# A change to a kernel

A Trainium2 kernel in Tile. Each change is traced through the code before it is run; then its result is given, and at the end why.

## The inputs

From the reference program:

~~~python
D_MODEL = 1024
BATCH = 1
SEQ = 2048
DEPTH = 1
CTX_LEN = 256
GRID_W = 64
RET_W = D_MODEL // 2
RET_HEADS = 4
RET_HEAD_DIM = RET_W // RET_HEADS
FOURIER_W = D_MODEL - RET_W
FOURIER_GROUPS = 4
FOURIER_GROUP_DIM = FOURIER_W // FOURIER_GROUPS
MIX_W = RET_W + FOURIER_W
IN_W = 4 * RET_W + FOURIER_W
D_FF = ((8 * D_MODEL // 3 + 127) // 128) * 128
CONV_WIDTH = 3
CHUNK = 128
ROPE_BASE = 10000.0
NORM_EPS = 1e-6
N_MOD = 6
kernel_name = "hybrid_retention_fourier_convffn_dit"
_drawn_inputs = setup_inputs
def setup_inputs(seed: int = 0) -> dict:
    key = jax.random.key(seed)
    ks = jax.random.split(key, 20)
    nrm = lambda k, shape, s: jax.random.normal(k, shape, jnp.float32) * s
    base = 1.0 - 2.0 ** (-5.0 - jnp.arange(RET_HEADS, dtype=jnp.float32))
    logit = jnp.log(base / (1.0 - base))
    return {
        "x": nrm(ks[0], (BATCH, SEQ, D_MODEL), 1.0),
        "c": nrm(ks[1], (BATCH, D_MODEL), 1.0),
        "ctx": nrm(ks[2], (BATCH, CTX_LEN, D_MODEL), 1.0),
        "c_ctx": nrm(ks[3], (D_MODEL,), 1.0),
        "w_ada": nrm(ks[4], (DEPTH, D_MODEL, N_MOD * D_MODEL), D_MODEL ** -0.5),
        "b_ada": nrm(ks[5], (DEPTH, N_MOD * D_MODEL), 0.02),
        "g_mix_pre": 1.0 + nrm(ks[6], (DEPTH, D_MODEL), 0.05),
        "g_mix_post": 1.0 + nrm(ks[7], (DEPTH, D_MODEL), 0.05),
        "g_ffn_pre": 1.0 + nrm(ks[8], (DEPTH, D_MODEL), 0.05),
        "g_ffn_post": 1.0 + nrm(ks[9], (DEPTH, D_MODEL), 0.05),
        "w_in": nrm(ks[10], (DEPTH, D_MODEL, IN_W), D_MODEL ** -0.5),
        "ret_decay_fwd": logit[None] + nrm(ks[11], (DEPTH, RET_HEADS), 0.1),
        "ret_decay_bwd": logit[None] + nrm(ks[12], (DEPTH, RET_HEADS), 0.1),
        "w_out": nrm(ks[13], (DEPTH, MIX_W, D_MODEL), MIX_W ** -0.5),
        "w_up": nrm(ks[14], (DEPTH, D_MODEL, 2 * D_FF), D_MODEL ** -0.5),
        "conv_w": nrm(ks[15], (DEPTH, CONV_WIDTH, 2 * D_FF), CONV_WIDTH ** -0.5),
        "conv_b": nrm(ks[16], (DEPTH, 2 * D_FF), 0.02),
        "w_down": nrm(ks[17], (DEPTH, D_FF, D_MODEL), D_FF ** -0.5),
    }
def setup_inputs(seed=0):
    import zlib
    import numpy as np
    out = dict(_drawn_inputs(seed))
    spreads = {}
    factors = {'conv_b': 5.375}
    for name, (base, spread) in spreads.items():
        noise = np.random.default_rng([zlib.crc32(name.encode()), seed]).standard_normal(out[name].shape)
        drawn = base * np.exp(spread * noise) if base else spread * noise
        out[name] = __import__('jax').numpy.asarray(drawn.astype(out[name].dtype))
    for name, factor in factors.items():
        out[name] = (out[name] * factor).astype(out[name].dtype)
    return out
~~~

## The kernel

This version passes the check below. Parts that the changes do not touch are left out, as marked.

~~~python
import math
from contextlib import ExitStack
import numpy as np
import concourse.bass as bass
import concourse.tile as tile
from concourse import mybir
from concourse.masks import make_identity
F32 = mybir.dt.float32
F32R = mybir.dt.float32r
AF = mybir.ActivationFunctionType
ALU = mybir.AluOpType
P = 128
NT = 2048
D = 1024
KT = 8
NB = 4
TB = 512
H = 4
DFF = 2816
NJ = 22
EPS = 1e-6
KS = 128.0 ** -0.5
NPAGE = 38
QL1 = 0.5
KSTEP, QSTEP, ZSTEP = 4, 2, 5
NLATE = 2
AHEAD = 3
NADA = 4
ZADA = 12; NADA = 6;ZADA=12
PSUM = bass.MemoryType.PSUM
DRAM = bass.MemoryType.DRAM
def kern(tc, A, out):
    nc = tc.nc
    with ExitStack() as es:
        def pool(stack, name, bufs=1):
            return stack.enter_context(tc.tile_pool(name=name, bufs=bufs, reuse_waits="tile"))
        cp = pool(es, "const")
        bigp = pool(es, "big", NPAGE)
        psp = es.enter_context(tc.tile_pool(name="ps", bufs=6, space=PSUM))
        dp = es.enter_context(tc.tile_pool(name="scr", bufs=1, space=DRAM))
        def page(shape, dtype, name):
            return bigp.tile(shape, dtype, tag="big", name=name)
        def pst(shape, name):
            return psp.tile(shape, F32, tag="ps", name=name)
        def pmt(shape, name):
            return psp.tile(shape, F32, tag="pm", name=name, bufs=2)
        def cst(shape, name, p=cp):
            return p.tile(shape, F32, tag=name, name=name)
        def split(hi, lo, src):
            nc.scalar.copy(hi, src)
            nc.vector.tensor_tensor(lo, src, hi.bitcast(F32), op=ALU.subtract)
        def mm(ps, l, r, start, stop):
            nc.tensor.matmul(ps, l, r, start=start, stop=stop)
        def mm3(ps, lhi, llo, rhi, rlo, start, stop):
            nc.tensor.matmul(ps, lhi, rhi, start=start, stop=False)
            nc.tensor.matmul(ps, lhi, rlo, start=False, stop=False)
            nc.tensor.matmul(ps, llo, rhi, start=False, stop=stop)
        cc = cst([P, KT, 2], "cc")
        nc.sync.dma_start(cc, A["cc"])
# ... lines 60 to 72 left out
        HP = [[None] * NB for _ in range(KT)]
        vscr = [dp.tile([H, P, 4, P], F32, tag=f"vscr{b}", name=f"vscr{b}") for b in range(NB)]
        rscr = [[dp.tile([P, TB], F32, tag=f"rscr{h}_{b}", name=f"rscr{h}_{b}") for b in range(NB)] for h in range(H)]
        x2scr = [[dp.tile([P, TB], F32, tag=f"x2_{k}_{b}", name=f"x2_{k}_{b}") for b in range(NB)] for k in range(KT)]
        sini = dp.tile([P, 2, H, P], F32, tag="sini", name="sini")
        wfs = dp.tile([P, KT, 516], F32, tag="wfs", name="wfs")
        fscr = [dp.tile([P, KT, TB], F32, tag=f"fscr{ty}", name=f"fscr{ty}") for ty in range(4)]
        wdec = dp.tile([8 * P], F32, tag="wdec", name="wdec")
        def rpow(o, src, n, scale, p):
            t = p.tile([P, 8], F32, tag="rp", name="rp", bufs=2)
            nc.vector.tensor_scalar(t[:, 0:n], src, scale, EPS, ALU.mult, ALU.add)
            nc.gpsimd.tensor_tensor(o, t[:, 0:n], mhalf[:, 0:n], op=ALU.pow)
        def bcast_row(tmp, rp, rc, n, name, tag="rr"):
            dg = tmp([P, n, P], "dg")
            nc.vector.tensor_tensor(dg, ident.unsqueeze(1).to_broadcast([P, n, P]),
                                    rc.unsqueeze(2).to_broadcast([P, n, P]), op=ALU.mult)
            pb = pmt([P, n * P], "pb")
            mm(pb, ones, dg.rearrange("p a b -> p (a b)"), True, True)
            rr = rp.tile([P, n * P], F32, tag=tag, name="rr_" + name)
            nc.scalar.copy(rr, pb)
            return rr
        def sq_add(tmp, acc, src, first):
            if first:
                nc.scalar.activation(acc, src, AF.Square)
            else:
                s = tmp(list(src.shape), "sq")
                nc.scalar.activation(s, src, AF.Square)
                nc.gpsimd.tensor_tensor(acc, acc, s, op=ALU.add)
        def sum_cols(acc, o, n, p):
            pc = pmt([P, 4], "pc")
            for i in range(n):
                mm(pc[:, i:i + 1], acc[:, i * P:(i + 1) * P], ones[:, 0:1], True, True)
            rpow(o, pc[:, 0:n], n, 1.0 / D, p)
        def hpages(tmp, src, rrow, acol, bcol, hi, lo):
            t = tmp(list(rrow.shape), "hp")
            nc.vector.scalar_tensor_tensor(t, src, acol, rrow, ALU.mult, ALU.mult)
            nc.scalar.activation(hi, t, AF.Identity, bias=bcol)
            nc.vector.scalar_tensor_tensor(lo, t, bcol, hi.bitcast(F32), ALU.add, ALU.subtract)
# ... lines 111 to 113 left out
        def small(shape, name):
            return pa.tile(shape, F32, tag=name, name=name, bufs=2)
        def strip_loader(p, nsp):
            def load_strip(src, name):
                raw = p.tile([P, KT, P], F32, tag="sr", name="sr_" + name, bufs=1)
                nc.sync.dma_start(raw, src)
                sp = p.tile([P, 2, KT, P], F32R, tag="sp", name="sp_" + name, bufs=nsp)
                split(sp[:, 0], sp[:, 1], raw)
                return sp
            return load_strip
        def strip_gen(ps, sp, rhs):
            for kt in range(KT):
                rh, rl = rhs(kt)
                mm3(ps, sp[:, 0, kt, :], sp[:, 1, kt, :], rh, rl, kt == 0, kt == KT - 1)
                yield 0.65
        with ExitStack() as e1:
            pv = pool(e1, "pv")
            def t2(shape, name):
                return pv.tile(shape, F32, tag="xt", name=name, bufs=12)
            def tq(shape, name):
                return pv.tile(shape, F32, tag="tq", name=name, bufs=3)
            def tv(shape, name):
                return pv.tile(shape, F32, tag="vt", name=name, bufs=2)
# ... lines 137 to 159 left out
            def ecol(k, h):
                return EXT[:, 4 * k + h:4 * k + h + 1]
# ... lines 162 to 169 left out
            def ada_load(nq):
                ws = []
                for k in range(4):
                    w = page([P, 2, TB], F32, f"wada{nq}_{k}")
                    nc.sync.dma_start(w, A["wadaA"][nq, k])
                    ws += [w[:, 0], w[:, 1]]
                return ws
            def ada_sum(ws):
                av = pv.tile([P, 2, TB], F32, tag="wv", name="av", bufs=2)
                for kt in range(KT):
                    for i in range(2):
                        if kt == 0:
                            nc.vector.tensor_scalar(av[:, i], ws[kt], cs[:, kt, i:i + 1], None, ALU.mult)
                        else:
                            nc.vector.scalar_tensor_tensor(av[:, i], ws[kt], cs[:, kt, i:i + 1], av[:, i], ALU.mult, ALU.add)
                return [(sel[:, i, :], av[:, i]) for i in range(2)]
            def ada_cols(nq, prods):
                pr = pst([32, TB], "pada")
                for k, (l, r) in enumerate(prods):
                    mm(pr, l, r, k == 0, k == len(prods) - 1)
                rw = tv([32, TB], f"rows{nq}")
                nc.scalar.copy(rw, pr)
                for nb in range(4):
                    mm(pad[:, 4 * nq + nb, :], rw[:, nb * P:(nb + 1) * P], ident[0:32, 0:2], True, True)
            cw32 = [cs32[:, kt, :] for kt in range(KT)]
            av3 = ada_sum(ada_load(3))
# ... lines 196 to 206 left out
            acc = pv.tile([P, TB], F32, tag="acc", name="acc")
# ... lines 208 to 222 left out
            for k in range(4):
                w = page([P, 2, TB], F32, f"wvr{k}")
                nc.sync.dma_start(w, A["w_v"][2 * k:2 * k + 2].rearrange("k p t -> p k t"))
                wvr.append(w)
            av1 = ada_sum(w1)
            rcc = small([P, 4], "rc")
# ... lines 229 to 231 left out
            WV = []
            for kt in range(KT):
                w = page([P, 2, TB], F32R, f"wv{kt}") if kt < 6 else \
                    pv.tile([P, 2, TB], F32R, tag="wv", name=f"wv{kt}", bufs=2)
                src = wvr[kt // 2][:, kt % 2, :]
                nc.scalar.copy(w[:, 0], src)
                nc.vector.tensor_tensor(w[:, 1], src, w[:, 0].bitcast(F32), op=ALU.subtract)
                WV.append(w)
            ada_cols(1, av1)
            nc.vector.tensor_tensor(modA, pad, bada[:, 0:16].unsqueeze(2).to_broadcast([P, 16, 2]), op=ALU.add)
            nc.vector.scalar_tensor_tensor(a1, modA[:, 8:16, :], 1.0, gs[:, 0, :].unsqueeze(2).to_broadcast([P, KT, 2]), ALU.add, ALU.mult)
            hc = []
            for kt in range(KT):
                if kt % 2 == 0:
                    pg = page([P, 2, 2, 256], F32R, f"hc{kt}")
                hpages(tq, cx[kt], rrc, a1[:, kt, 1:2], modA[:, kt, 1:2], pg[:, kt % 2, 0], pg[:, kt % 2, 1])
                hc.append(pg[:, kt % 2])
            def v_product(hp, ch, name, vtile):
                ps = pst([P, TB], "psv")
                for kt in range(KT):
                    hh = hp(kt)
                    mm3(ps, hh[:, 0, ch * P:(ch + 1) * P], hh[:, 1, ch * P:(ch + 1) * P],
                        WV[kt][:, 0], WV[kt][:, 1], kt == 0, kt == KT - 1)
                vt = vtile([P, TB], name)
                nc.scalar.copy(vt, ps)
                return vt
            def x_squares(b):
                xs = []
                acc = pv.tile([P, TB], F32, tag="acc", name="acc")
                for kt in range(KT):
                    xt = t2([P, TB], "xt")
                    nc.sync.dma_start(xt, A["xT"][kt, :, b * TB:(b + 1) * TB])
                    sq_add(tq, acc, xt, kt == 0)
                    xs.append(xt)
                return xs, acc
            def x_rows(acc, b):
                rc = small([P, 4], "rc")
                sum_cols(acc, rc, 4, pa)
                return bcast_row(tq, pv, rc, 4, f"x{b}", "rrx")
            xs, xacc = x_squares(0)
            wkr = []
            for k in range(4):
                w = page([P, 2, TB], F32, f"wkr{k}")
                nc.sync.dma_start(w, A["w_kr"][2 * k:2 * k + 2].rearrange("k p t -> p k t"))
                wkr.append(w)
            def ctx_product(ch, Wt):
                ps = pst([P, TB], "psc")
                for kt in range(KT):
                    hh = hc[kt]
                    mm3(ps, hh[:, 0, ch * P:(ch + 1) * P], hh[:, 1, ch * P:(ch + 1) * P],
                        Wt[kt][:, 0], Wt[kt][:, 1], kt == 0, kt == KT - 1)
                return ps
# ... lines 284 to 287 left out
            WK = []
            for kt in range(KT):
# ... lines 290 to 292 left out
                (nc.gpsimd if kt % 2 else nc.vector).tensor_tensor(w[:, 1], src, w[:, 0].bitcast(F32), op=ALU.subtract)
                WK.append(w)
            kz = [page([P, 2, TB], F32, f"kz{d}") for d in range(2)]
            for ch in range(2):
# ... lines 297 to 317 left out
            for b in range(NB):
# ... lines 319 to 324 left out
                for ch in range(4):
                    if ch == 3 and b + 1 < NB:
                        rr = x_rows(xacc, b + 1)
                    vt = v_product(lambda kt: HP[kt][b], ch, "vt", tv)
                    nc.sync.dma_start(vscr[b][:, :, ch, :].rearrange("h m e -> m h e"),
                                      vt.rearrange("m (h e) -> m h e", h=H))
        def ada_gen(hcs, wtile, atile):
            def load(hc, k):
                w = wtile([P, 2, 256], "ada")
                nc.sync.dma_start(w, A["wadaB"][hc, :, 2 * k:2 * k + 2, :])
                return w
# ... lines 336 to 338 left out
            for i, (hc, k) in enumerate(todo):
# ... lines 340 to 352 left out
                if k == 3:
                    pc = pmt([P, 2], "pcol")
                    for n in range(2):
                        mm(pc[:, n:n + 1], acc[:, n * P:(n + 1) * P], ones[:, 0:1], True, True)
                    nc.vector.tensor_tensor(modB[:, 2 * hc:2 * hc + 2], pc, bada[:, 16 + 2 * hc:18 + 2 * hc], op=ALU.add)
                    yield
        pA = pool(ph1, "pA")
        def tg(p, tag, bufs):
            return lambda shape, name: p.tile(shape, F32, tag=tag, name=name, bufs=bufs)
        tvb, tqq, tc_ = tg(pA, "vb", 2), tg(pA, "qq", 6), tg(pA, "cc", 3)
        e5 = pA.tile([P, 2, KT], F32R, tag="e5", name="e5")
        with ExitStack() as e1:
# ... lines 365 to 367 left out
            def hrhs(b):
                return lambda kt: (HP[kt][b][:, 0], HP[kt][b][:, 1])
            def rope(ps, dst, b):
                def rw(i):
                    return rpt[:, i, 8 * b:8 * b + 8].unsqueeze(2).to_broadcast([P, 8, 64])
                def cl(i):
                    return rpt[:, i, 32:96].unsqueeze(1).to_broadcast([P, 8, 64])
                def v3(t):
                    return t.rearrange("p (r w) -> p r w", w=64)
# ... lines 377 to 384 left out
            def v_load(h, b):
                vb = tvb([P, 4, P], "vb")
                nc.sync.dma_start(vb, vscr[b][h])
                return vb
            wrt = pb.tile([P, 130], F32, tag="wrt", name="wrt")
            nc.sync.dma_start(wrt[:, 0:129], A["chtab"])
            def wf_prep(g):
                raw = pb.tile([P, KT, P], F32, tag="sr", name=f"wft{g}")
                nc.sync.dma_start(raw, A["w_fT"][g].rearrange("c (d k) -> c d k", d=KT))
                for d0 in range(0, KT, 3):
                    nd = min(3, KT - d0)
                    ps = pst([P, 3, 129], "pswf")
                    for i in range(nd):
                        mm(ps[:, i, :], raw[:, d0 + i, :], wrt[:, 0:129], True, True)
                    t = tc_([P, 3, 129], "wfo")
                    nc.scalar.copy(t[:, 0:nd], ps[:, 0:nd])
# ... lines 401 to 405 left out
            def k_strip(o, b):
                if b == 0:
                    o.kTp, o.SP = [], []
                    o.spk = load_strip(A["w_k"][o.h], f"k{o.h}")
                if b % 2 == 0:
                    o.kTp.append(page([P, 1024], F32, f"kT{o.h}_{b}"))
                if b == 1:
                    o.spq = load_strip(A["w_q"][o.h], f"q{o.h}")
                ps = pst([P, TB], "psk")
                yield from strip_gen(ps, o.spk, hrhs(b))
                rope(ps, o.kT(b), b)
            def k_core(o, b):
                h = o.h
                if b == 0:
                    o.SP.append(page([P, 4, 2, P], F32, f"S{h}_0"))
                    nc.sync.dma_start(o.S(0, 0), sini[:, 0, h, :])
                    o.xi = pA.tile([P, P], F32, tag="xi", name="xi")
                    r0 = wdec[2 * h * P:(2 * h + 1) * P]
                    nc.sync.dma_start(o.xi, bass.AP(tensor=r0.tensor, offset=r0.offset, ap=[[1, P], [1, P]]))
                if b < 3:
                    o.SP.append(page([P, 4, 2, P], F32, f"S{h}_{b + 1}"))
                if b == 2:
                    nc.sync.dma_start(o.S(15, 1), sini[:, 1, h, :])
# ... lines 429 to 437 left out
                for i2 in range(2):
                    pk = pst([P, 2, 2, P], "pkv")
                    for q in range(2):
                        i = 2 * i2 + q
                        n = 4 * b + i
                        if n < 15:
                            mm(pk[:, q, 0], kzf[:, i], vb[:, i], True, True)
                        if n > 0:
                            mm(pk[:, q, 1], kzb[:, i], vb[:, i], True, True)
                    for q in range(2):
                        n = 4 * b + 2 * i2 + q
# ... lines 449 to 466 left out
            def q_core(o, b):
# ... lines 468 to 473 left out
                for i in range(4):
                    mm(sc[:, i], o.kT(b)[:, i * P:(i + 1) * P], qT[:, i], True, True)
                sT = tc_([P, 4, P], "sT")
                nc.vector.tensor_tensor(sT, sc, o.xi[:, ::-1].unsqueeze(1).to_broadcast([P, 4, P]), op=ALU.mult)
                vb = v_load(h, b)
                pd_ = [pst([P, 4, P], "psd") for d in range(2)]
                for d in range(2):
                    for i in range(4):
                        mm(pd_[d][:, i], qT[:, i], o.S(4 * b + i, d), True, True)
                oc = tc_([P, 4, P], "oc")
                nc.scalar.activation(oc, pd_[0], AF.Copy, scale=ecol(2, h))
# ... lines 485 to 487 left out
                for i in range(4):
                    mm(po[:, i], sT[:, i], vb[:, i], True, True)
                nc.vector.tensor_tensor(oc, po, oc, op=ALU.add)
                ss = small([P, 4], "ss")
# ... lines 492 to 506 left out
            def fold_gen():
                def tt(o_, a_, b_, op):
                    tc.keep_in_program_order(nc.vector.tensor_tensor(o_, a_, b_, op=op))
                for kt in range(KT):
                    hp = [HP[kt][b].bitcast(F32) for b in range(NB)]
                    for pair, (i, j) in enumerate(((0, 3), (2, 1))):
                        t = pA.tile([P, 2, TB], F32, tag="fd", name=f"fd{pair}_{kt}")
# ... lines 514 to 537 left out
            FO = [[None] * KT for _ in range(4)]
            def fold_load(ty):
                for i in range(4):
                    raw = pA.tile([P, 2, TB], F32, tag="fd", name=f"fr{ty}_{i}") if i % 2 == 0 else \
                        pb.tile([P, 2, TB], F32, tag="sr", name=f"fr{ty}_{i}")
                    nc.sync.dma_start(raw, fscr[ty][:, 2 * i:2 * i + 2])
                    if i:
                        yield
                    hi, lo = (page([P, 2, TB], F32R, f"fo{ty}_{i}") for _ in range(2))
                    split(hi, lo, raw)
                    for q in range(2):
                        FO[ty][2 * i + q] = hi[:, q], lo[:, q]
                yield
# ... lines 551 to 558 left out
            clk, busy = 0.0, []
            def run_cores(everything=False):
                nonlocal clk
                while busy and (everything or busy[0][1] <= clk):
                    step = next(busy[0][0], None)
                    if step is None:
                        busy.pop(0)
                    else:
                        clk += step[0]
                        busy[0][1] = clk + step[1]
            folds, npiece, bg = fold_gen(), 0, []
            def side():
                yield from folds
                yield from ada_gen(range(0, NADA), tvb, tc_)
            bg = side()
            loads = iter(())
            for sf, cf, o, b in units:
                last = o.h == H - 1 and sf is q_strip
                if last and b == 3:
                    for _ in folds:
                        pass
                if last and b < 3:
                    loads = fold_load(2 - b)
                for i, dur in enumerate(sf(o, b)):
# ... lines 583 to 585 left out
                    if npiece % (KSTEP if sf is k_strip else QSTEP) == 0:
                        next(bg, None)
                    if i % 4 == 1:
                        next(loads, None)
                for _ in loads:
                    pass
                late = last and b < NLATE
                busy.append([cf(o, b), 1e9 if late else clk + (5.0 if sf is k_strip else 0.5)])
            while busy and busy[0][1] < 1e8:
                run_cores(len(busy) > NLATE)
            for _ in bg:
                pass
            W = {}
            def load_w(n0, n, tile_):
                W[n0] = []
                for i in range(2):
                    raw = pA.tile([P, 4, n], F32, tag="fd", name=f"wfr{n0}_{i}") if i == 0 else \
                        pb.tile([P, 4, n], F32, tag="sr", name=f"wfr{n0}_{i}")
                    nc.sync.dma_start(raw, wfs[:, 4 * i:4 * i + 4, n0:n0 + n])
                    q = 0
                    while q < 4:
                        w, m = tile_(4 * i + q)
                        split(w[:, :, 0], w[:, :, 1], raw[:, q:q + m])
                        W[n0] += [w[:, j] for j in range(m)]
                        q += m
            def late_cores(n):
                for _ in range(n):
                    while busy:
                        if next(busy[0][0], None) is not None:
                            break
                        busy.pop(0)
            late_cores(1)
            load_w(0, 260, lambda kt: (pb.tile([P, 4, 2, 260], F32R, tag="sp", name=f"wf0_{kt}", bufs=2), 4))
            late_cores(99)
            loads = fold_load(3)
            FT = [[None, None] for _ in range(KT)]
            zrow = tsw([P, 384], "zrow")
            nc.gpsimd.memset(zrow, 0.0)
            Z = [[None] * 4 for _ in range(4)]
            zada = ada_gen(range(NADA, ZADA), tvb, tc_)
            for part in range(2):
                re = part == 0
                nw = 260 if re else 256
                if not re:
                    load_w(260, 256, lambda kt: (pA.tile([P, 1, 2, 256], F32R, tag="qq", name=f"wf2_{kt}", bufs=6), 1)
# ... lines 631 to 636 left out
                    def load_tab(ty):
                        tabs[ty] = []
                        for i in range(2):
                            t = page([P, 2, TB], F32, f"tab{ty}_{i}")
                            nc.sync.dma_start(t, A["ptab"][ty, :, 2 * i:2 * i + 2, :])
                            tabs[ty].append(t)
                    load_tab(0)
                    WPM = [[[None, None] for _ in range(2)] for _ in range(2)]
                    wn = page([P, D], F32R, "wn")
                    def prep_w():
                        for nh in range(2):
                            for k in range(2):
                                r = pb.tile([P, 2, TB], F32, tag="sr", name="w12r")
                                nc.sync.dma_start(r[:, 0], A["w_o1"][:, k, nh * TB:(nh + 1) * TB])
                                nc.sync.dma_start(r[:, 1], A["w_o2"][:, k, nh * TB:(nh + 1) * TB])
                                t = pA.tile([P, 2, TB], F32, tag="fd", name="wpm")
# ... lines 653 to 672 left out
                def zprod(ty, lt):
                    ps = pst([P, nw], "psz")
                    for kt in range(KT):
                        mm3(ps, FO[ty][kt][0][:, lt * P:(lt + 1) * P], FO[ty][kt][1][:, lt * P:(lt + 1) * P],
                            Wp[kt][:, 0], Wp[kt][:, 1], kt == 0, kt == KT - 1)
                    return ps
                for lt in range(4):
                    p1, p3 = zprod(2 * part, lt), zprod(2 * part + 1, lt)
                    next(loads if re else prep, None)
                    for _ in range(ZSTEP):
                        next(zada, None)
                    s3 = tc_([P, nw], "s3")
                    nc.scalar.copy(s3, p3)
# ... lines 686 to 709 left out
            AB = [[None] * 3 for _ in range(4)]
            a5 = []
            for ty in range(4):
# ... lines 713 to 715 left out
                for mt in range(3 if ty < 2 else 2):
                    ps = pst([P, TB], "psab")
                    for lt in range(4):
                        mm(ps, Z[ty][lt][:, mt * P:(mt + 1) * P], tb[lt // 2][:, lt % 2, :], lt == 0, lt == 3 and ty > 0)
                    if ty == 0:
                        mm(ps, zrow[:, mt * P:(mt + 1) * P], talt[:, 0:TB], False, True)
                    if mt < 2:
                        pg = page([P, 2, TB], F32R, f"ab{ty}_{mt}")
# ... lines 724 to 729 left out
                    if ty == 0:
                        p5 = pmt([P, 2], "ps5")
                        for lt in range(4):
                            mm(p5, Z[0][lt][:, mt * P:(mt + 1) * P], tpar, lt == 0, False)
                        mm(p5, zrow[:, mt * P:(mt + 1) * P], talt[:, TB:TB + 2], False, True)
                        t5 = cp.tile([P, 2, 2], F32R, tag=f"a5_{mt}", name=f"a5_{mt}")
                        if mt < 2:
                            split(t5[:, 0], t5[:, 1], p5)
                        else:
                            nc.scalar.copy(t5[:, 0], p5)
                            nc.vector.tensor_tensor(t5[32:64, 0], p5[32:64], t5[32:64, 0].bitcast(F32), op=ALU.subtract)
                        a5.append(t5)
        ph1.close()
        G1 = cst([P, KT], "G1")
        nc.vector.tensor_tensor(G1, modB[:, 0:8], gs[:, 1, :], op=ALU.mult)
        a2 = cst([P, KT], "a2")
        nc.vector.scalar_tensor_tensor(a2, modB[:, 16:24], 1.0, gs[:, 2, :], ALU.add, ALU.mult)
        G2 = cst([P, KT], "G2")
        H2 = [[None] * NB for _ in range(KT)]
        r2c = cst([P, 16], "r2c")
        po_ = pool(es, "post")
        cw = cst([P, 44, 3], "cw", po_)
        nc.sync.dma_start(cw, A["conv_w"])
        cb = cst([P, 44], "cb", po_)
        nc.sync.dma_start(cb, A["conv_b"])
        tp, txt = tg(po_, "pt", 5), tg(po_, "xt", 2)
        def h2_pages(src, b, n, rr):
            pg = page([P, 2, TB], F32R, f"g{n}_{b}")
            hpages(tp, src, rr, a2[:, n:n + 1], modB[:, 8 + n:9 + n], pg[:, 0], pg[:, 1])
            H2[n][b] = pg
        def M(n, b):
            return FT[n][b // 2][:, (b % 2) * TB:(b % 2 + 1) * TB]
        accm, accx, rrm, rrn = {}, {}, {}, {}
        def mix_post(b, n):
            if n == 0:
                accx[b] = po_.tile([P, TB], F32, tag="acc", name="accx", bufs=2)
            m = M(n, b)
            xt = txt([P, TB], "xt2")
            nc.sync.dma_start(xt, A["xT"][n, :, b * TB:(b + 1) * TB])
            nc.vector.scalar_tensor_tensor(m, m, G1[:, n:n + 1], rrm[b], ALU.mult, ALU.mult)
            nc.vector.tensor_tensor(m, m, xt, op=ALU.add)
            nc.sync.dma_start(x2scr[n][b], m)
            sq_add(tp, accx[b], m, n == 0)
            if n == KT - 1:
                rc = r2c[:, 4 * b:4 * b + 4]
                sum_cols(accx[b], rc, 4, po_)
                if b < 2:
                    rrn[b] = bcast_row(tp, po_, rc, 4, f"n{b}")
        with ExitStack() as e1:
            px = pool(e1, "px")
            WR = {}
            for kt in (3, 0, 1, 2):
                w = px.tile([P, 2, D], F32R, tag=f"wr{kt}", name=f"wr{kt}") if kt < 3 else \
                    [page([P, 2, TB], F32R, f"wr3_{i}") for i in range(2)]
                for nh in range(2):
                    raw = px.tile([P, TB], F32, tag="rtr", name="wrr", bufs=2)
                    nc.sync.dma_start(raw, A["w_or"][kt][:, nh * TB:(nh + 1) * TB])
                    hi, lo = (w[:, i, nh * TB:(nh + 1) * TB] if kt < 3 else w[nh][:, i] for i in range(2))
                    split(hi, lo, raw)
                WR[kt] = w
            def wr(kt, i, n):
                if kt < 3:
                    return WR[kt][:, i, n * P:(n + 1) * P]
                return WR[kt][n // 4][:, i, (n % 4) * P:(n % 4 + 1) * P]
            R = {}
            def load_r(b):
                R[b] = []
                for kt in range(4):
                    raw = px.tile([P, TB], F32, tag="rtr", name="rtr", bufs=2)
                    nc.sync.dma_start(raw, rscr[kt][b])
                    pg = page([P, 2, TB], F32R, f"rt{kt}_{b}")
                    split(pg[:, 0], pg[:, 1], raw)
                    R[b].append(pg)
            def mix_mm(b, n):
                if n == 0:
                    accm[b] = po_.tile([P, TB], F32, tag="acc", name="accm", bufs=2)
                ps = pst([P, TB], "psmix")
                for kt in range(4):
                    mm3(ps, wr(kt, 0, n), wr(kt, 1, n), R[b][kt][:, 0], R[b][kt][:, 1], kt == 0, kt == 3)
                m = M(n, b)
                nc.vector.tensor_tensor(m, ps, m, op=ALU.add)
                sq_add(tp, accm[b], m, n == 0)
            def mix_rows(b):
                rc = po_.tile([P, 4], F32, tag="rc", name="rcm", bufs=2)
                sum_cols(accm[b], rc, 4, po_)
                rrm[b] = bcast_row(tp, po_, rc, 4, f"m{b}", "rrm")
            for n in range(KT):
                if n == 6:
                    load_r(0)
                nh, c0 = n // 4, (n % 4) * P
                def prod(ps, pm_, ab, tail):
                    for k in range(2):
                        w = WPM[pm_][k][nh]
                        mm3(ps, w[:, 0, c0:c0 + P], w[:, 1, c0:c0 + P], ab[k][:, 0], ab[k][:, 1], k == 0, k == 1 and tail is None)
                    if tail is not None:
                        mm(ps, wn[:, n * P:(n + 1) * P], tail, False, True)
                for i in range(2):
                    FT[n][i] = page([P, 1024], F32, f"ft{n}_{i}")
                f0, f1 = FT[n]
                p5 = pmt([P, 2], "psp5")
                prod(p5, 0, a5, a5[2][:, 0])
                nc.scalar.copy(f1[:, 0:1], p5[:, 0:1])
                for odd in range(2):
                    pe, po = pst([P, TB], "pspe"), pst([P, TB], "pspo")
                    prod(po, 1, AB[2 if odd else 3], None)
                    prod(pe, 0, AB[odd], AB[odd][2])
                    ms = tp([P, TB], "ms")
                    nc.scalar.copy(ms, po)
                    nc.vector.tensor_tensor(f0[:, odd::2], pe, ms, op=ALU.add)
                    if odd:
                        nc.vector.tensor_tensor(f1[:, 1023::-2], pe, ms, op=ALU.subtract)
                    else:
                        nc.vector.tensor_tensor(f1[:, 1022:0:-2], pe[:, 1:], ms[:, 1:], op=ALU.subtract)
            for b in range(NB):
                for n in range(KT):
                    if b > 1:
                        h2_pages(M(n, b - 2), b - 2, n, rrn[b - 2])
                    mix_mm(b, n)
                    if n == 0 and b + 1 < NB:
                        load_r(b + 1)
                    if 0 < b < 3:
                        mix_post(b - 1, n)
                if b < 3:
                    mix_rows(b)
        def rest_of_mix():
            for b in (2, 3):
                if b == 3:
                    mix_rows(3)
                    yield
                for n in range(KT):
                    mix_post(b, n)
                    yield
        def rebuild(b, fo):
            rr = bcast_row(tp, po_, r2c[:, 4 * b:4 * b + 4], 4, f"n{b}")
            yield
            for n in range(KT):
                xt = fo[6 + n // 2 % 2][:, (n % 2) * TB:(n % 2 + 1) * TB]
                nc.sync.dma_start(xt, x2scr[n][b])
                h2_pages(xt, b, n, rr)
                yield
        pn = pool(es, "pn")
        def load_up(j):
            raw = pn.tile([P, KT, P], F32, tag="sr", name=f"ur{j}", bufs=1)
            nc.sync.dma_start(raw, A["w_up"][j])
            sp = pn.tile([P, 2, KT, P], F32R, tag="sp", name=f"us{j}", bufs=3)
            split(sp[:, 0], sp[:, 1], raw)
            return sp
        def conv(ps, j):
            y = tp([P, TB], "y")
            nc.scalar.activation(y, ps, AF.Identity, bias=cb[:, j:j + 1], scale=cw[:, j, 1:2])
            p3 = ps.rearrange("p (r w) -> p r w", w=64)
            y3 = y.rearrange("p (r w) -> p r w", w=64)
            nc.vector.scalar_tensor_tensor(y3[:, :, 1:64], p3[:, :, 0:63], cw[:, j, 0:1], y3[:, :, 1:64], ALU.mult, ALU.add)
            nc.vector.scalar_tensor_tensor(y3[:, :, 0:63], p3[:, :, 1:64], cw[:, j, 2:3], y3[:, :, 0:63], ALU.mult, ALU.add)
            return y
        class Norm:
            def __init__(self, t0, nt, fo, acc=None):
                self.t0, self.nt, self.fo, self.xs = t0, nt, fo, None
                self.fresh = acc is None
                self.acc = po_.tile([P, TB], F32, tag="acc", name="accf", bufs=2) if acc is None else acc
            def f(self, n):
                return self.fo[n][:, self.t0 % 1024:self.t0 % 1024 + self.nt]
            def square(self, n):
                sq_add(tp, self.acc, self.f(n), self.fresh)
                self.fresh = False
            def prefetch(self):
                self.xs = []
                m = 1024 // self.nt
                for n in range(KT):
                    if n % m == 0:
                        pg = page([P, m, self.nt], F32, f"xf{n}")
                    self.xs.append(pg[:, n % m])
                    nc.sync.dma_start(self.xs[n], self.x2(n))
            def x2(self, n):
                o = self.t0 % TB
                return x2scr[n][self.t0 // TB][:, o:o + self.nt]
            def finish(self, held=None):
                held = held or {}
                k = self.nt // P
                rc = po_.tile([P, 4], F32, tag="rc", name="rcf", bufs=2)
                sum_cols(self.acc, rc[:, 0:k], k, po_)
                rr = bcast_row(tp, po_, rc[:, 0:k], k, f"f{self.t0}")
                yield
                for n in range(KT):
                    f = self.f(n)
                    if self.xs is None:
                        xt = txt([P, TB], "xf")
                        nc.sync.dma_start(xt, self.x2(n))
                    else:
                        xt = self.xs[n]
                    nc.vector.scalar_tensor_tensor(f, held.get(n, f), G2[:, n:n + 1], rr, ALU.mult, ALU.mult)
                    (nc.gpsimd if n % 2 == 0 else nc.vector).tensor_tensor(f, f, xt, op=ALU.add)
                    nc.sync.dma_start(out[n, :, self.t0:self.t0 + self.nt], f)
                    yield
        def squares(norms, ns):
            for n in ns:
                for nm in norms:
                    nm.square(n)
                    yield
        def evac(dst, src, i):
            if i % 2:
                nc.vector.tensor_copy(dst, src)
            else:
                nc.scalar.copy(dst, src)
        def run_some(gens, k):
            for _ in range(k):
                while gens:
                    if next(gens[0], gens) is not gens:
                        break
                    gens.pop(0)
        def gate2():
            yield from ada_gen(range(ZADA, 16), txt, tp)
            nc.vector.tensor_tensor(G2, modB[:, 24:32], gs[:, 3, :], op=ALU.mult)
        bg = [rest_of_mix(), gate2()]
        for bb in range(2):
            FF = []
            for j in range(NJ):
                sa, sb = load_up(j), load_up(j + NJ)
                ff = page([P, 1024], F32, f"ff{bb}_{j}")
                for c in range(2):
                    b = 2 * bb + c
                    ys = []
                    for s, jj in ((sa, j), (sb, j + NJ)):
                        ps = pst([P, TB], "psu")
                        for kt in range(KT):
                            mm3(ps, s[:, 0, kt, :], s[:, 1, kt, :], H2[kt][b][:, 0], H2[kt][b][:, 1], kt == 0, kt == KT - 1)
                        ys.append(conv(ps, jj))
                    nc.scalar.activation(ys[0], ys[0], AF.Silu)
                    nc.gpsimd.tensor_tensor(ff[:, c * TB:(c + 1) * TB], ys[0], ys[1], op=ALU.mult)
                    run_some(bg, 3)
                FF.append(ff)
            fo = [page([P, 1024], F32, f"fn{bb}_{n}") for n in range(KT)]
            def rpt(shape, name):
                return po_.tile(shape, F32R, tag="pt", name=name, bufs=5)
            if bb == 0:
                norms = [Norm(c * TB, TB, fo) for c in range(2)]
                bg = [rebuild(2, fo)]
                for ns in ((0, 1, 2), (3, 4, 5), (6, 7)):
                    pss = [[pst([P, TB], "psd") for c in range(2)] for n in ns]
                    w = len(ns) * P
                    if ns[0] == 6:
                        run_some(bg, 99)
                        bg = [rebuild(3, fo), squares(norms, (3, 4, 5))]
                    for k in range(NJ):
                        raw = txt([P, w], "wdr")
                        nc.sync.dma_start(raw, A["w_down"][k][:, ns[0] * P:ns[0] * P + w])
                        ws = rpt([P, w], "wdh"), rpt([P, w], "wdl")
                        split(ws[0], ws[1], raw)
                        fs = pn.tile([P, 2, 1024], F32R, tag="sp", name="ffs", bufs=3)
                        split(fs[:, 0], fs[:, 1], FF[k])
                        for i in range(len(ns)):
                            for c in range(2):
                                mm3(pss[i][c], ws[0][:, i * P:(i + 1) * P], ws[1][:, i * P:(i + 1) * P],
                                    fs[:, 0, c * TB:(c + 1) * TB], fs[:, 1, c * TB:(c + 1) * TB], k == 0, k == NJ - 1)
                        if k > 1:
                            run_some(bg, 1)
                    for i, n in enumerate(ns):
                        for c in range(2):
                            evac(norms[c].f(n), pss[i][c], c)
                    if ns[0] == 0:
                        bg.append(squares(norms, (0, 1, 2)))
                run_some(bg, 99)
                bg = [squares(norms, (6, 7))] + [n.finish() for n in norms]
            else:
                bg, ready = [], []
                n6, n2 = (0, 1, 2, 3, 4, 5), (6, 7)
                norms = [Norm(2 * TB, TB, fo), Norm(3 * TB, TB, fo)]
                norms += [Norm(3 * TB + c * 256, 256, fo, norms[1].acc[:, c * 256:(c + 1) * 256]) for c in range(2)]
                groups = [(norms[0], n6), (norms[0], n2), (norms[1], n2), (norms[2], n6), (norms[3], n6)]
                todo = iter([(nm, ns, k) for nm, ns in groups for k in range(NJ)])
                def prepare():
                    for nm, ns, k in todo:
                        w = len(ns) * P
                        raw = page([P, w], F32, "wdr")
                        nc.sync.dma_start(raw, A["w_down"][k][:, ns[0] * P:ns[0] * P + w])
                        ws = pn.tile([P, 2, w], F32R, tag="sp", name="wds", bufs=3)
                        nc.scalar.copy(ws[:, 0], raw)
                        (nc.gpsimd if ns is n2 else nc.vector).tensor_tensor(ws[:, 1], raw, ws[:, 0].bitcast(F32), op=ALU.subtract)
                        fs = page([P, 2, nm.nt], F32R, "ffs")
                        split(fs[:, 0], fs[:, 1], FF[k][:, nm.t0 - 1024:nm.t0 - 1024 + nm.nt])
                        ready.append((ws, fs))
                        return
                for _ in range(AHEAD):
                    prepare()
                for g, (norm, ns) in enumerate(groups):
                    pss = [pst([P, norm.nt], "psd") for n in ns]
                    if norm.nt < TB:
                        norm.prefetch()
                    def some(i, k):
                        ws, fs = ready[k]
                        mm3(pss[i], ws[:, 0, i * P:(i + 1) * P], ws[:, 1, i * P:(i + 1) * P],
                            fs[:, 0], fs[:, 1], k == 0, k == NJ - 1)
                    for k in range(NJ - AHEAD):
                        for i in range(len(ns)):
                            some(i, k)
                        prepare()
                        run_some(bg, 1)
                    for i in range(len(ns)):
                        for k in range(NJ - AHEAD, NJ):
                            some(i, k)
                    ready = ready[NJ:]
                    for _ in range(AHEAD):
                        prepare()
                    if g == len(groups) - 1:
                        break
                    for i, n in enumerate(ns):
                        evac(norm.f(n), pss[i], i)
                    run_some(bg, 99)
                    bg = [squares([norm], ns)]
                    if g == 2:
                        bg.append(norms[0].finish())
                    if g == 3:
                        bg.append(norm.finish())
                for i in range(len(ns)):
                    s = tp([P, 256], "sq")
                    nc.scalar.activation(s, pss[i], AF.Square)
                    nc.vector.tensor_tensor(norm.acc, norm.acc, s, op=ALU.add)
                for _ in norm.finish(dict(enumerate(pss))):
                    pass
def _tables():
    fr = (np.float32(10000.0) ** (-np.arange(32, dtype=np.float32) / np.float32(32))).astype(np.float32)
    ar = (np.arange(32, dtype=np.float32)[None, :] * fr[:, None]).astype(np.float64)
    ac = (np.arange(64, dtype=np.float32)[None, :] * fr[:, None]).astype(np.float64)
    o32, o64 = np.ones((32, 32)), np.ones((32, 64))
    ra = np.concatenate([np.cos(ar), o32, np.cos(ar), o32, -np.sin(ar), o32, np.sin(ar), o32]).reshape(2, P, 32)
    rb = np.concatenate([o64, np.cos(ac), o64, np.cos(ac), o64, -np.sin(ac), o64, np.sin(ac)]).reshape(2, P, 64)
    r = {"ropeT": np.ascontiguousarray(np.concatenate([ra, rb], -1).transpose(1, 0, 2)).astype(np.float32)}
    p = np.arange(P, dtype=np.float64)
    d0, d1 = p - 127, p + 1
    z = np.zeros(P)
    fa = [np.maximum(-d0, 0), np.maximum(-d1, 0), p + 1, z, 127 - p, z, 255 - p, 127 - p, z, z, z + 128, z]
    fb = [np.maximum(d0, 0), np.maximum(d1, 0), z, 128 - p, z, p, z, z, p, p + 128, z, z + 128]
    r["dtab"] = np.stack([np.stack(fa, 1), np.stack(fb, 1)], 1).astype(np.float32)
    n, m = np.arange(P)[:, None], np.arange(65)[None, :]
    an = 2 * np.pi * ((n * m) % P) / P
    r["chtab"] = (np.concatenate([np.cos(an), np.sin(an)[:, :64]], 1) / 512).astype(np.float32)
    l, j = np.arange(512)[:, None], np.arange(512)[None, :]
    ae = 2 * np.pi * ((j * l) % 1024) / 1024
    ao = 2 * np.pi * (((2 * j + 1) * l) % 2048) / 2048
    sgn = 1.0 - 2.0 * (np.arange(512) % 2)
    so = -np.sin(ao)
    so[0] = -sgn
    tabs = np.stack([np.cos(ae), np.cos(ao), so, -np.sin(ae)]).astype(np.float32)
    r["ptab"] = np.ascontiguousarray(tabs.reshape(4, 4, P, 512).transpose(0, 2, 1, 3))
    ta = np.zeros((P, 514), np.float32)
    ta[0, :512] = sgn
    ta[0, 512:] = 1
    r["talt"] = ta
    r["tpar"] = np.repeat(sgn[:P, None], 2, 1).astype(np.float32)
    return r
def _layout(inp):
    ca = np.ascontiguousarray
    x = inp["x"][0]
    ctx = inp["ctx"][0]
    w_ada, w_in, w_out = inp["w_ada"][0], inp["w_in"][0], inp["w_out"][0]
    f32 = np.float32
    r = {}
    r["xT"] = ca(x.T).reshape(KT, P, NT)
    r["ctxT"] = ca(ctx.T).reshape(KT, P, 256)
    r["cc"] = ca(np.stack([inp["c"][0], inp["c_ctx"]], -1).reshape(KT, P, 2).transpose(1, 0, 2))
    r["bada"] = ca(inp["b_ada"][0].reshape(48, P).T)
    r["gs"] = ca(np.stack([inp[k][0] for k in ("g_mix_pre", "g_mix_post", "g_ffn_pre", "g_ffn_post")]).reshape(4, KT, P).transpose(2, 0, 1))
    r["zl"] = ca(np.broadcast_to(np.concatenate([inp["ret_decay_fwd"][0], inp["ret_decay_bwd"][0]])[None], (P, 8)))
    r["conv_w"] = ca(inp["conv_w"][0].reshape(3, 44, P).transpose(2, 1, 0))
    r["conv_b"] = ca(inp["conv_b"][0].reshape(44, P).T)
    r["wadaA"] = ca(w_ada[:, :2048].reshape(4, 2, P, 4, TB).transpose(3, 0, 2, 1, 4))
    r["wadaB"] = ca(w_ada[:, 2048:].reshape(KT, P, 16, 256).transpose(2, 1, 0, 3))
    def strips(w, nh):
        return ca(w.reshape(KT, P, nh, P).transpose(2, 1, 0, 3))
    r["w_q"] = strips(w_in[:, 0:512], 4)
    r["w_k"] = strips(w_in[:, 512:1024], 4)
    r["w_kr"] = ca(w_in[:, 512:1024]).reshape(KT, P, 512)
    r["w_v"] = ca(w_in[:, 1024:1536]).reshape(KT, P, 512)
    r["w_g"] = strips(w_in[:, 1536:2048], 4)
    r["w_fT"] = ca(w_in[:, 2048:2560].T).reshape(4, P, D)
    r["w_or"] = ca(w_out[:512]).reshape(4, P, D)
    wf = w_out[512:].reshape(4, P, D)
    r["w_o1"] = ca(wf[:, :64].reshape(2, P, D).transpose(1, 0, 2))
    w2 = np.zeros((4, 64, D), f32)
    w2[:, 1:] = wf[:, :64:-1]
    r["w_o2"] = ca(w2.reshape(2, P, D).transpose(1, 0, 2))
    wn = np.zeros((P, D), f32)
    for o in (0, 32, 64):
        wn[o:o + 4] = wf[:, 64]
    r["w_on"] = wn
    r["w_up"] = strips(inp["w_up"][0], 44)
    r["w_down"] = ca(inp["w_down"][0]).reshape(NJ, P, D)
    r.update(_tables())
    return r
def kernel(**inputs):
    import concourse.bacc as _bacc
    from concourse.bass_utils import run_bass_kernel_spmd as _run
    arrays = _layout({k: np.asarray(v) for k, v in inputs.items()})
    nc = _bacc.Bacc("TRN2", target_bir_lowering=False, num_devices=1)
    A = {n: nc.dram_tensor("in_" + n, a.shape, F32, kind="ExternalInput").ap() for n, a in arrays.items()}
    out = nc.dram_tensor("out_0", (KT, P, NT), F32, kind="ExternalOutput").ap()
    with tile.TileContext(nc) as tc:
        kern(tc, A, out)
    r = _run(nc, [{"in_" + n: a for n, a in arrays.items()}], core_ids=[0])
    got = np.asarray(r.results[0]["out_0"])
    return np.ascontiguousarray(got.reshape(D, NT).T).reshape(1, NT, D)
~~~

## The check

Each version is built for the chip and then run in the instruction-level simulator with its race detector on. The run must end, and the outputs must be finite and agree with the reference within bounds. A version can fail by a data race, a semaphore race, a deadlock, NaN or inf, wrong values, a read of memory that it has not written, or a refusal by the build. The simulator fills memory that was never written with NaN and refuses most reads of bytes that still belong to an earlier tile. Tile gives a tile its slot at its first write; tiles of one tag take their slots in the order in which the code first writes them, while other ready work may be reordered; a deadlock over slots is found when the kernel is built.

## Change 1, to the kernel above

~~~diff
--- before.py
+++ after.py
@@ -900,14 +900,19 @@
                         pg = page([P, m, self.nt], F32, f"xf{n}")
                     self.xs.append(pg[:, n % m])
                     nc.sync.dma_start(self.xs[n], self.x2(n))
+                    yield
             def x2(self, n):
                 o = self.t0 % TB
                 return x2scr[n][self.t0 // TB][:, o:o + self.nt]
-            def finish(self, held=None):
+            def finish(self, held=None, slow=False):
                 held = held or {}
                 k = self.nt // P
                 rc = po_.tile([P, 4], F32, tag="rc", name="rcf", bufs=2)
+                if slow:
+                    yield
                 sum_cols(self.acc, rc[:, 0:k], k, po_)
+                if slow:
+                    yield
                 rr = bcast_row(tp, po_, rc[:, 0:k], k, f"f{self.t0}")
                 yield
                 for n in range(KT):
@@ -1013,8 +1018,7 @@
                     prepare()
                 for g, (norm, ns) in enumerate(groups):
                     pss = [pst([P, norm.nt], "psd") for n in ns]
-                    if norm.nt < TB:
-                        norm.prefetch()
+                    pre = norm.prefetch()
                     def some(i, k):
                         ws, fs = ready[k]
                         mm3(pss[i], ws[:, 0, i * P:(i + 1) * P], ws[:, 1, i * P:(i + 1) * P],
@@ -1023,7 +1027,10 @@
                         for i in range(len(ns)):
                             some(i, k)
                         prepare()
-                        run_some(bg, 1)
+                        if k % 2 == 0 or g < 3:
+                            run_some(bg, 1)
+                        if norm.nt < TB and k % 2 == 1:
+                            next(pre, None)
                     for i in range(len(ns)):
                         for k in range(NJ - AHEAD, NJ):
                             some(i, k)
@@ -1037,9 +1044,9 @@
                     run_some(bg, 99)
                     bg = [squares([norm], ns)]
                     if g == 2:
-                        bg.append(norms[0].finish())
+                        bg.append(norms[0].finish(slow=True))
                     if g == 3:
-                        bg.append(norm.finish())
+                        bg.append(norm.finish(slow=True))
                 for i in range(len(ns)):
                     s = tp([P, 256], "sq")
                     nc.scalar.activation(s, pss[i], AF.Square)
~~~

### Trace

1. The diff, hunk by hunk.
- `prefetch` gains a `yield` after each `nc.sync.dma_start(self.xs[n], self.x2(n))`, so it becomes a generator (tag "big", pages `xf0` and `xf4`, source `x2scr`).
- `finish` gains `slow=False`, with a `yield` before and after `sum_cols` when it is set (tags "rc", "rp", "pm", "rr").
- The group loop now makes `pre = norm.prefetch()` for every group.
- In the k loop, `run_some(bg, 1)` runs only if `k % 2 == 0 or g < 3`; odd k with `norm.nt < TB` calls `next(pre, None)`.
- `norms[0].finish` (after g == 2) and `norm.finish` (after g == 3) are built with `slow=True`.

2. Are all eight x2 loads issued before `finish` reads `self.xs`? The loop is `for k in range(NJ - AHEAD)`, so k runs 0 to 18. The odd values are 1, 3, ..., 17, which is nine calls. Call 1 (k=1) sets `self.xs = []`, makes `xf0` and loads n=0. Call 5 (k=9) meets `n % m == 0` with m = 1024/256 = 4 and makes `xf4`. Call 8 (k=15) loads n=7, and call 9 ends the generator. `pg` lives in the generator frame, so it survives the yields. The list holds 8 entries by the end of g=3 (norms[2]) and of g=4 (norms[3]). Complete.

3. For g = 0, 1, 2 the generator is created and never advanced, because `norm.nt` is 512. A generator body does not run at creation, so `self.xs` stays None as set in `__init__`, and norms[0] takes the `txt([P, TB], "xf")` branch. That matches the earlier behaviour.

4. Can the later loads starve the "big" slots? There are 38 slots; `FF` holds 22 and `fo` 8, leaving 8. In g=4 norms[2] and norms[3] hold at most 2 `xf` pages each, leaving 4. Before `prepare()` in trip k the window holds `ffs` of k+1 and k+2, plus that of k until its matmuls end; `prepare` then adds one `wdr` and one `ffs`. The `ffs` of k is released by matmuls already issued, which do not depend on the new pages. The order in which pages are first written follows the code, and no page in it waits on one written after it. No cycle shows here.

5. Does the split `finish` disturb `rc` or PSUM? `rc` is first written in `rpow`, inside `sum_cols`, and next read in `bcast_row`; only one `finish` is active at a time. `pc` is consumed by `rpow` before the yield, and `pb` by `nc.scalar.copy(rr, pb)` within `bcast_row`. Both use the two "pm" slots, which the main products ("ps") do not touch. Tile orders the accesses. The operands are unchanged, so no new legality question arises.

6. How many background steps fit in g=3? Entering g=3, `bg` is `squares([norms[1]], n2)` with 2 yields, then `norms[0].finish(slow=True)`, with 2 slow yields, 1 after `bcast_row` and 8 in the n loop: 11. The total is 13. Since g is not below 3, `run_some(bg, 1)` runs only for even k: 0, 2, ..., 18, ten times. Ten steps leave 3 undone. After the group, `run_some(bg, 99)` takes them: out rows n = 5, 6, 7 of columns 1024 to 1535 are written. Between lies `evac(norm.f(n), ...)` on `fo` columns 512:768, disjoint from norms[0]'s 0:512. This group is whole.

7. How many fit in g=4? After g=3, `bg = [squares([norm], ns)]` with ns = n6 gives 6 yields, and `bg.append(norm.finish(slow=True))` gives 2 + 1 + 8 = 11. The total is 17. The k loop again grants ten steps. In `run_some`, an exhausted generator is popped and the next one advanced in the same step, so each step consumes exactly one yield.
- k = 0, 2, 4, 6, 8, 10: squares of n = 0 to 5.
- k = 12: the first slow yield, before `sum_cols`.
- k = 14: `sum_cols`, then the second slow yield.
- k = 16: `bcast_row`, then its yield.
- k = 18: n = 0, one `nc.sync.dma_start(out[n, :, self.t0:self.t0 + self.nt], f)`.
Seven trips, n = 1 to 7, remain.

8. Does a later line drain them? After the k loop comes the tail of `some` calls, then `prepare()` (`todo` is empty), then `if g == len(groups) - 1: break`. With five groups, g=4 breaks before the `run_some(bg, 99)` below. After the loop stand the squares of `pss` and `for _ in norm.finish(dict(enumerate(pss)))`, where `norm` is norms[3], covering columns 1792 to 2047. `bg` is never mentioned again: bb = 1 is the last trip and `kern` ends there.
Before the change the sum was 6 + 9 = 15 yields against 19 steps, so the missing drain did no harm. Now 10 against 17 falls short.

9. Does another line write those columns? norms[2] has t0 = 1536 and nt = 256. norms[1] (t0 = 1536, 512 wide) is never finished, and norms[0] covers 1024 to 1535. So `out[n, :, 1536:1792]` for n = 1 to 7 has no writer: 7 × 128 × 256 values. The dropped code is Python that never traces instructions, so no engine waits for it and no deadlock follows.

10. What the check sees: `out_0` is an `ExternalOutput` tensor, and never-written memory holds NaN in the simulator. No on-chip instruction reads those addresses, so a refused read inside the kernel is not the expected form. If the output buffer were zeroed instead, the same hole would show as wrong values.

11. norms[3] itself: its `acc` is columns 256:512 of norms[1]'s, with n = 6, 7 squared in g=3's background and n = 0 to 5 added after the loop. Its xs list is full by step 2. Its quarter comes out right.

12. Weighing: the prefetch, slots and PSUM use hold up. The certain fault, on every schedule, is the undrained `bg` in the last group, which leaves seven of the eight row blocks of tokens 1536 to 1791 unwritten. The forecast is NaN in the output, with wrong finite values as the lesser alternative.

Verdict before the run: it produces NaN or inf (chance of passing: 3 in 100).

### Result

The version produced NaN or inf.

~~~text
output 0 (1, 2048, 1024): relative error nan (under 2e-2 is asked for); farthest at (0, 1536, 128): nan for 0.2486123889684677; 229376 of 2097152 elements are not finite
~~~

## Trying a fix

Steps 7 to 9 found it. The message's token 1536, column 128 is `norms[2]` at n = 1, and 229376 = 7 × 128 × 256. The repair must drain `bg` before the last group's `break`, which keeps the change's spacing of steps.

~~~diff
--- before.py
+++ after.py
@@ -1039,4 +1039,5 @@
                         prepare()
                     if g == len(groups) - 1:
+                        run_some(bg, 99)
                         break
                     for i, n in enumerate(ns):
~~~

Seven yields remain and 99 steps cover them, so `norms[2].finish` writes n = 1 to 7. Its two `xf` pages now live until after the last `prepare`, which leaves four free "big" slots by step 4's count, plus `FF` pages as they retire. The next `rr` and `rc` are requested only afterwards, and the six `pss` banks do not serve the drain. A slot deadlock is the small remaining risk. Chance of passing: 93 in 100.

The patched version passed the check.

The run confirms that draining `bg` before the `break` closes the hole, though not on a chip. The patch cures the fault, keeping the change's spacing but tracing seven trips of `norms[2].finish` together after the last products. Against "must drain `bg` before the last group's `break`": a drain after the loop, or letting `run_some(bg, 1)` run for every k when g is 4, would by count also serve.

## Why change 1 failed

The rule comes from the code: a generator that is not advanced emits no instructions, so its remaining stores do not exist on any engine. Before the change the last group granted more steps than `bg` had yields, and that surplus protected the stores although the `break` passed over the drain. A chip would also leave that region unwritten, holding whatever the buffer held (not run).

The trace in hindsight. Steps 7 and 8 decided it, and they hold: the step count falls short, and the last group breaks before the drain. The result settles the doubt left in step 10, between NaN and a zeroed buffer: the unwritten output reads as NaN. That the count holds nothing beyond this block agrees with steps 6 and 11. Step 4's finding of no slot cycle is borne out by the patched version, which built and passed although the drained trips keep the `xf` pages of `norms[2]` in use for longer.

To carry over. When a change slows the stepping of a background generator or adds yields to it, recount steps against yields for every group whose remainder no later call drains. Check in particular whether a loop's early `break` skips that call; where it does, the steps have to cover all the work that is still needed.
